# A change to a kernel

A Trainium2 kernel in raw Bass. Each change is traced through the code before it is run; then its result is given, and at the end why.

## The inputs

From the reference program:

~~~python
D_MODEL = 1024
BATCH = 1
SEQ = 512
DEPTH = 2
DEC_BATCH = 8
DEC_SEQ = 8
PAST_LEN = 4096
PAGE_SIZE = 128
HEAD_DIM = 64
H_A = 8
H_B = 8
H_C = D_MODEL // HEAD_DIM
D_A = H_A * HEAD_DIM
D_B = H_B * HEAD_DIM
D_C = H_C * HEAD_DIM
LORA_W = 64
LORA_A = 64
LORA_G = 128
RW_SPLITS = (D_A, 2 * D_A, 3 * D_A, 3 * D_A + LORA_W, 3 * D_A + LORA_W + LORA_A)
RW_COLS = 3 * D_A + LORA_W + LORA_A + LORA_G
FOX_COLS = 3 * D_B + H_B
EVEN_COLS = RW_COLS + FOX_COLS
ODD_COLS = 3 * D_C
D_FF = 4 * D_MODEL
DIL_PAIRS = ((128, 1), (512, 4), (2048, 16))
MAX_WINDOW = max(w for w, _ in DIL_PAIRS)
Q_BLOCK = 128
ROPE_THETA = 10000.0
NORM_EPS = 1e-6
LNX_EPS = 64e-5
ATTN_SCALE = HEAD_DIM ** -0.5
N_EVEN = (DEPTH + 1) // 2
N_ODD = DEPTH // 2
f32 = jnp.float32
kernel_name = "rwkv7_fox_dilated_hybrid_step"
~~~

The reference program's inputs, by name, type and shape:

~~~text
x_prompt: float32 [1, 512, 1024]
x_sample: float32 [8, 8, 1024]
cache_fox_k: float32 [1, 320, 128, 8, 64]
cache_fox_v: float32 [1, 320, 128, 8, 64]
cache_fox_logf: float32 [1, 320, 128, 8]
state_rwkv_wkv: float32 [1, 8, 8, 64, 64]
state_rwkv_shift: float32 [1, 8, 1792]
state_dil_k: float32 [1, 8, 2048, 16, 64]
state_dil_v: float32 [1, 8, 2048, 16, 64]
page_table: int32 [8, 32]
c_prompt: float32 [1, 1024]
c_sample: float32 [8, 1024]
ada_w: float32 [2, 2, 1024, 3072]
ada_b: float32 [2, 2, 3072]
norm_pre: float32 [2, 2, 1024]
norm_post: float32 [2, 2, 1024]
mlp_up: float32 [2, 1024, 4096]
mlp_down: float32 [2, 4096, 1024]
ev_w_in: float32 [1, 1024, 3336]
ev_w_out: float32 [1, 1024, 1024]
rw_mu: float32 [1, 1792]
rw_w0: float32 [1, 512]
rw_w2: float32 [1, 64, 512]
rw_a0: float32 [1, 512]
rw_a2: float32 [1, 64, 512]
rw_g2: float32 [1, 128, 512]
rw_k_k: float32 [1, 512]
rw_k_a: float32 [1, 512]
rw_r_k: float32 [1, 8, 64]
rw_lnx_w: float32 [1, 512]
rw_lnx_b: float32 [1, 512]
fox_b_f: float32 [1, 8]
od_w_in: float32 [1, 1024, 3072]
od_w_out: float32 [1, 1024, 1024]
~~~

## The kernel

This version passes the check below. Parts that the changes do not touch are left out, as marked.

~~~python
from contextlib import ExitStack
import numpy as np
import concourse.bass as bass
from concourse import mybir
P = 128
D = 1024
KC = D // P
NPR = 512
NSEQ, NNEW = 8, 8
NDEC = NSEQ * NNEW
TOK = NPR + NDEC
HALF = TOK // 2
NTILE = NPR // P
HD = 64
# ... lines 15 to 36 left out
def shape_constants():
    i = np.arange(P)
    a, b = i[:, None], i[None, :]
    one = lambda m: m.astype(np.float32)
# ... lines 41 to 53 left out
    seq, t = r // NNEW, r % NNEW
    upto8 = np.zeros((P, NDEC))
    upto8[:NDEC] = -1.0 * ((seq[:, None] == seq[None, :]) & (t[:, None] <= t[None, :]))
    common["upto8"] = upto8
    own = np.zeros((P, NSEQ))
    own[:NDEC] = seq[:, None] == np.arange(NSEQ)[None, :]
    common["own"] = own
    mask_new = np.zeros((P, NDEC))
# ... lines 62 to 75 stand in the diff
    rw["reset"] = reset
    odd = {}
    sw = np.zeros((P, P))
    for h in (0, HD):
        for e in range(HD // 2):
            sw[h + HD // 2 + e, h + e] = -1
            sw[h + e, h + HD // 2 + e] = 1
    odd["swap"] = sw
# ... lines 84 to 103 left out
    def pack(d):
        at, n = {}, 0
# ... lines 106 to 113 left out
class Steps:
    def __init__(self, eng, sem, start=0):
        self.eng, self.sem, self.base, self.n = eng, sem, start, 0
    def go(self, ins):
        self.n += 1
        return ins.then_inc(self.sem, 1)
# ... lines 120 to 124 left out
def build_trunk(nc, I, O):
# ... lines 126 to 128 left out
    def sem(name):
        count[0] += 1
        live.append(nc.alloc_semaphore(name=f"{name}_{count[0]}"))
        return live[-1]
# ... lines 133 to 137 left out
            def _(pool):
                nc.clear_and_free_semaphores(done)
    def recycling(f):
# ... lines 141 to 145 left out
    def sb(scope, name, shape, dt=F32):
        count[0] += 1
        return scope.enter_context(nc.sbuf_tensor(f"{name}_{count[0]}", shape, dt))
    bank = [top.enter_context(nc.psum_tensor(f"bank{i}", [P, 512], F32)) for i in range(8)]
    flat = lambda t: t[:, :, :].rearrange("p a b -> p (a b)")
    (at_c, _), (at_rw, _), (at_od, _) = shape_constants()
    width = lambda at: sum(n for _, n in at.values())
    xT = sb(top, "xT", [P, KC, TOK])
    hT = sb(top, "hT", [P, KC, TOK])
# ... lines 155 to 157 left out
    C = {k: cst[:, o:o + n] for k, (o, n) in at_c.items()}
# ... lines 159 to 170 left out
    ident = C["ident"]
# ... lines 172 to 201 left out
    def load_weights(eng, k, lo, hi):
        view, _, parts = segs[k]
        def one(i, s):
# ... lines 205 to 360 left out
                def _(pool):
                    pool.wait_ge(small_in, 16 * len(small))
                    for i in range(2):
                        nc.gpsimd.indirect_dma_start(lfp[i][:, :], None, lf_src, bass.IndirectOffsetOnAxis(ap=pt_col[:, i:i + 1], axis=0),
                                                     bounds_check=319, oob_is_err=False).then_inc(lf_in[i], 16)
# ... lines 366 to 439 left out
    def renorm(sub, add, whole=False):
# ... lines 441 to 524 left out
    def project_gated(k, rhs, sub, before=None):
# ... lines 526 to 560 left out
        _, n, parts = segs[k]
# ... lines 562 to 568 left out
                def one(i, s):
                    split(i, s + 1)
                    evacuate(i, s)
# ... lines 572 to 588 left out
                def _(sp):
                    if on_sp:
                        on_sp(sp)
                    stream(sp, k)
# ... lines 593 to 608 left out
                    def one(i, s):
                        room(i, s)
                        for c in range(KC):
                            last = chunk(s, c)
                        last.then_inc(unit_ok, 1)
# ... lines 614 to 662 left out
                def _(pool):
                    if on_pool:
                        on_pool(pool)
    def project_mixed(k, sub):
        project_gated(k, split_views(hT), sub, before=mixed_split())
# ... lines 668 to 705 left out
        for src, c0, n, rows in jobs:
# ... lines 707 to 749 left out
            def _(sp):
                store(sp, prompt_out.rearrange("(t p) n -> p t n", p=P), rows[:, 0:NTILE, :])
                store(sp, sample_out, rows[0:NDEC, NTILE, :])
    def attend_prompt(npairs, qT, kT, vrows, chunk0, bias_of, scope, S, PT, late_mask=None):
# ... lines 754 to 758 left out
        score_ok, add_ok, max_ok, exp_ok, inv_ok, dg_ok, pt_ok, ptc_ok, sum_ok, o_ok, oc_ok = (
            sem(n) for n in ("score_ok", "add_ok", "max_ok", "exp_ok", "inv_ok", "dg_ok", "pt_ok", "ptc_ok", "sum_ok", "o_ok", "oc_ok"))
# ... lines 761 to 883 left out
    def attend_past(nt, E, KR, VR, LEAD, chunk0, Q, KNEW, VNEW, load_k, load_v, bias_of, new_bias_of):
# ... lines 885 to 887 left out
        W = 64 * E
# ... lines 889 to 902 left out
        with ExitStack() as sc:
# ... lines 904 to 921 left out
            with nc.Block() as block:
                @block.sync
                def _(sp):
                    for t in range(NT_):
                        if t >= KR:
                            sp.wait_ge(kt_ok, (t - KR + 1) * E)
                        load_k(sp, t, K[t % KR], k_in[t % KR])
# ... lines 929 to 1039 left out
                def _(dve):
# ... lines 1041 to 1118 left out
                    for vb in range(2 * E):
                        nb = 4 // E
                        for half_ in range(E):
                            for hp in range(2):
                                c, col = chunk0 + 4 * half_, NPR + vb * nb * 8
                                src = bank[vb][64 * hp:64 * hp + 64, :].rearrange("d (b e j r) -> d e j b r", b=nb, e=E, j=4)[:, half_, :, :, 8 * hp:8 * hp + 8]
# ... lines 1125 to 1148 left out
    def fox(decay):
        with ExitStack() as outer:
# ... lines 1151 to 1155 left out
            with ExitStack() as sc:
# ... lines 1157 to 1164 left out
                f_mm, z_ok, e_ok, f_d = sem("f_mm"), sem("z_ok"), sem("e_ok"), sem("f_d")
# ... lines 1166 to 1201 left out
                def act_extra(act):
                    nc.scalar.copy(split_views(hT)[0], split_views(yT)[0]).then_inc(moved, 1)
                def dve_extra(dve):
                    nc.vector.tensor_copy(split_views(hT)[1], split_views(yT)[1]).then_inc(moved, 1)
# ... lines 1206 to 1209 left out
                    nc.vector.tensor_tensor(nbias[:, :, :, :].rearrange("p b h q -> p b h q"),
                                            bank[5][0:NDEC, 0:8].unsqueeze(1).unsqueeze(3).to_broadcast([NDEC, NSEQ, 8, 8]),
                                            C["mask_new"][0:NDEC, :].rearrange("p (b q) -> p b q", b=NSEQ).unsqueeze(2).to_broadcast([NDEC, NSEQ, 8, 8]),
                                            ALU.add).then_inc(new_c, 1)
                    nc.vector.tensor_copy(KNEW[:, :, :], qkvT[:, 4:8, NPR:TOK]).then_inc(new_c, 1)
# ... lines 1215 to 1222 left out
                    def _(dve):
                        nc.vector.memset(VNEW[NDEC:P, :], 0.0).then_inc(vn, 1)
                        nc.vector.tensor_copy(VNEW[0:NDEC, :], vrows[0:NDEC, 4, :]).then_inc(vn, 1)
                        dve.wait_ge(vn, 2)
# ... lines 1227 to 1229 left out
                with nc.Block() as block:
                    @block.tensor
                    def _(pe):
                        for h in range(8):
                            nc.tensor.matmul(bank[h][:, :], minus[:, h, :], ncum[:, :], start=True, stop=True).then_inc(nb_mm, 1)
                    @block.scalar
                    def _(act):
                        for h in range(0, 8, 2):
                            act.wait_ge(nb_mm, h + 1)
                            nc.scalar.copy(key_bias(h), bank[h][:, :]).then_inc(nb_out, 1)
                    @block.vector
                    def _(dve):
                        for h in range(1, 8, 2):
                            dve.wait_ge(nb_mm, h + 1)
                            nc.vector.tensor_copy(key_bias(h), bank[h][:, :]).then_inc(nb_out, 1)
                        dve.wait_ge(nb_out, 8)
# ... lines 1246 to 1249 left out
                    def _(sp):
                        all_stored(sp)
            def load_page(cache):
                src = I[cache][0].rearrange("n p h d -> n p (h d)")
                def load(sp, n, dst, done):
                    page = sp.value_load(pt_sb[0:1, n:n + 1], min_val=0, max_val=319)
                    sp.dma_start(dst[:, :], src[ds(page, 1), :, :].rearrange("a p n -> p (a n)")).then_inc(done, 16)
                return load
            def bias_of(vs, t0, n):
                v = decay[:, vs, :, t0:t0 + n].rearrange("p h t -> p t h")
                return v.unsqueeze(3).to_broadcast([P, n, 8, 8])
            attend_past(PAGES, 1, 8, 16, 2, 4, (QB, QH, QL), KNEW, VNEW, load_page("cache_fox_k"), load_page("cache_fox_v"), bias_of,
                        lambda s: nbias[:, s, :, :])
    def rwkv():
        with ExitStack() as sc:
            p = sb(sc, "p", [P, RWC, TOK])
            d = sb(sc, "d", [P, 12, TOK])
            e = sb(sc, "e", [P, 4, 2, TOK])
# ... lines 1268 to 1275 stand in the diff
            gT = yT
            cs = hT[:, 0:4, :]
            tmp = hT[:, 4:8, :]
            sh_in, rc_in, sh_t, sh_o, l_t, l_o = (sem(n) for n in ("sh_in", "rc_in", "sh_t", "sh_o", "l_t", "l_o"))
            dif, lerp, lst = sem("dif"), sem("lerp"), flat(bonus)[0:9, 0:RW_COLS]
            shrow = flat(hT)[0:NSEQ, 0:RW_COLS]
            dd = e[:, :, :, :].rearrange("p a b c -> p (a b) c")
            diff = lambda c: (d[:, c, :] if c < 12 else dd[:, c - 12, :])
            with nc.Block() as block:
# ... lines 1285 to 1302 left out
                def _(act):
                    act.wait_ge(l_t, 1)
                    for g in range(4):
                        n = 512 if g < 3 else 256
                        nc.scalar.copy(lst[:, g * 512:g * 512 + n], bank[1 + g][0:9, 0:n]).then_inc(l_o, 1)
                @block.vector
                def _(dve):
# ... lines 1310 to 1321 left out
                    for c in range(RWC):
                        nc.vector.scalar_tensor_tensor(p[:, c, :], diff(c), vec[:, V_MU + c:V_MU + c + 1], p[:, c, :], ALU.mult, ALU.add).then_inc(lerp, 1)
# ... lines 1324 to 1327 left out
            with nc.Block() as block:
                @block.sync
                def _(sp):
                    all_stored(sp)
                @block.scalar
                def _(act):
# ... lines 1334 to 1336 left out
                    for j, (kind, c) in enumerate(jobs):
                        act.wait_ge(lm, j + 1)
                        for h in range(2):
                            ps, cols = bank[2 * (j % 2) + h][:, 0:HALF], slice(h * HALF, (h + 1) * HALF)
# ... lines 1341 to 1348 left out
                def _(pe):
                    pe.wait_ge(th, 2)
                    for j, (kind, c) in enumerate(jobs):
# ... lines 1352 to 1354 left out
                        src = (tw, p[64:128, 12, :], tg)[kind]
# ... lines 1356 to 1359 left out
                def _(dve):
                    for c in range(4):
                        nc.vector.tensor_scalar(d[:, 4 + c, :], p[:, 4 + c, :], vec[:, V_KK + c:V_KK + c + 1], None, ALU.mult).then_inc(kk1, 1)
                    dve.wait_ge(kk1, 4)
                    nc.vector.tensor_tensor(e[:, :, 0, :], d[:, 4:8, :], d[:, 4:8, :], ALU.mult).then_inc(kk2, 1)
            def head_sums(src, sem_ok):
# ... lines 1366 to 1373 left out
            with nc.Block() as block:
                @block.tensor
                def _(pe):
                    head_sums(lambda c: e[:, c, 0, :], s1)(pe)
                    pe.wait_ge(b_in, 1)
                    pe.wait_ge(n1, 8)
                    head_sums(lambda c: bonus[:, c, :], bs)(pe)
                @block.scalar
                def _(act):
                    st = Steps(act, sa)
                    act.wait_ge(s1, 1)
                    for c, h, cols in halves:
                        nc.scalar.activation(e[:, c, 1, cols], bank[2 * c + h][:, 0:HALF], ACT.Sqrt).then_inc(n1, 1)
# ... lines 1387 to 1392 left out
                def _(dve):
# ... lines 1394 to 1410 left out
                    dve.sem_inc(b_in, 1)
                    st(nc.vector.tensor_tensor(d[:, 8:12, :], d[:, 8:12, :], d[:, 4:8, :], ALU.mult))
                    dve.wait_ge(sa, 3)
                    st.go(nc.vector.tensor_copy(pend[:, :, 0:8], e[:, :, 1, HD - 1:NPR:HD]))
                    st.go(nc.vector.tensor_copy(pend[:, :, 8:16], e[:, :, 1, NPR + NNEW - 1:TOK:NNEW]))
                    st.settle()
                    st.go(nc.vector.tensor_tensor(e[:, :, 1, :], e[:, :, 1, :], p[:, 0:4, :], ALU.mult))
# ... lines 1418 to 1597 stand in the diff
        pfl = flat(p)
        halves = env["halves"]
        s0T = pfl[:, 1024:3072].rearrange("p (a b v) -> p a b v", a=4, b=NSEQ)
        s0v = pfl[0:64, 3072:7168].rearrange("p (b h k) -> p b h k", b=NSEQ, h=8)
        vx = flat(d)[0:NDEC, 8 * TOK:8 * TOK + 1024].rearrange("p (m b v) -> p m b v", m=2, b=NSEQ)
        sxt = flat(d)[:, 8 * TOK + 1024:8 * TOK + 1536].rearrange("p (a m t) -> p a m t", a=4, m=2)
        cols = slice(NPR, TOK)
        s0_in, s0_t, s0_o, x_ok, x_o, r_ok, r_o, u_ok, u_o, y_ok, y_o = (
            sem(n) for n in ("s0_in", "s0_t", "s0_o", "x_ok", "x_o", "r_ok", "r_o", "u_ok", "u_o", "y_ok", "y_o"))
        v_ex, st_ok, st_a, st_o, f_t, f_o = (sem(n) for n in ("v_ex", "st_ok", "st_a", "st_o", "f_t", "f_o"))
        with nc.Block() as block:
            @block.sync
            def _(sp):
                sp.dma_start(s0v, I["state_rwkv_wkv"][0].rearrange("b h v k -> v b h k")).then_inc(s0_in, 16)
            @block.tensor
            def _(pe):
# ... lines 1614 to 1620 left out
                for h in range(8):
                    pr, hb = h // 2, slice(64 * (h % 2), 64 * (h % 2) + 64)
# ... lines 1623 to 1626 left out
                pe.wait_ge(x_o, 1)
# ... lines 1628 to 1630 left out
                pe.wait_ge(r_o, 1)
                for h in range(8):
                    hc = slice(h * 64, h * 64 + 64)
# ... lines 1634 to 1636 left out
                pe.wait_ge(r_o, 2)
                for h in range(8):
                    hc = slice(h * 64, h * 64 + 64)
# ... lines 1640 to 1642 left out
                for h in range(8):
                    pr, hb, hc = h // 2, slice(64 * (h % 2), 64 * (h % 2) + 64), slice(h * 64, h * 64 + 64)
# ... lines 1645 to 1647 left out
                last.then_inc(y_ok, 1)
                for h in range(8):
                    pr, hb, hc = h // 2, slice(64 * (h % 2), 64 * (h % 2) + 64), slice(h * 64, h * 64 + 64)
                    pe.wait_ge(v_ex, h + 1)
                    nc.tensor.matmul(bank[pr][hb, :], row[0:NDEC, 1, hc], vx[:, 0, :, :].rearrange("p b v -> p (b v)"), start=True, stop=False)
                    nc.tensor.matmul(bank[pr][hb, :], row[0:NDEC, 2, hc], vx[:, 1, :, :].rearrange("p b v -> p (b v)"), start=False, stop=True).then_inc(st_ok, 1)
# ... lines 1654 to 1666 left out
            def _(act):
                act.wait_ge(u_ok, 1)
                nc.scalar.mul(nU[0:NDEC, :], bank[7][0:NDEC, :], -1.0).then_inc(u_o, 1)
            @block.vector
            def _(dve):
# ... lines 1672 to 1683 left out
                for h in range(8):
                    hc = slice(h * 64, h * 64 + 64)
# ... lines 1686 to 1702 left out
        m_ok, sq, v_ok, sd_ok, fin = (sem(n) for n in ("m_ok", "sq", "v_ok", "sd_ok", "fin"))
# ... lines 1704 to 1707 left out
            def _(sp):
                store(sp, O["wkv_s"].rearrange("b h v k -> v b h k"), s0v)
                store(sp, O["wkv_p"].rearrange("h v k -> v h k"), rsb[0:64, :].rearrange("p (h k) -> p h k", h=8))
                all_stored(sp)
# ... lines 1712 to 1723 left out
            def _(act):
                act.wait_ge(v_ok, 1)
                for c, h, cs_ in halves:
                    nc.scalar.activation(z[:, c, cs_], bank[2 * c + h][:, 0:HALF], ACT.Sqrt, bias=eps_lnx, scale=1.0 / HD).then_inc(sd_ok, 1)
# ... lines 1728 to 1768 left out
                    def _(pool):
                        pool.wait_ge(oc_in, 16)
                        for c in range(16):
                            pool.wait_ge(sw_ok, c + 1)
                            nc.gpsimd.tensor_tensor(qkvT[:, c, :], qkvT[:, c, :], R["cos"], ALU.mult).then_inc(cos_ok, 1)
# ... lines 1774 to 1794 left out
                    def _(sp):
                        all_stored(sp)
# ... lines 1797 to 1801 left out
                    def _(dve):
                        nc.vector.tensor_copy(KNEW[:, :, :], qkvT[:, 8:16, NPR:TOK]).then_inc(nw, 1)
                        nc.vector.memset(VNEW[NDEC:P, :], 0.0).then_inc(nw, 1)
                        nc.vector.tensor_copy(VNEW[0:NDEC, :], vrows[0:NDEC, 4, :]).then_inc(nw, 1)
                        dve.wait_ge(nw, 3)
# ... lines 1807 to 1812 left out
                    def _(sp):
                        all_stored(sp)
# ... lines 1815 to 1842 left out
                def _(dve):
                    inverse(dve, std1, inv1)
                    add_chunks(dve, scaled, added)
                    dve.wait_ge(added, KC)
# ... lines 1847 to 1888 left out
def kernel(**inputs):
# ... lines 1890 to 1893 left out
    for name in _INS:
        a = np.ascontiguousarray(inputs[name])
        arrays[f"in_{name}"] = a
        ins[name] = nc.dram_tensor(f"in_{name}", a.shape, mybir.dt.from_np(a.dtype), kind="ExternalInput").ap()
    for name, (_, a) in zip(("cst_common", "cst_rwkv", "cst_odd"), shape_constants()):
        arrays[f"in_{name}"] = a
        ins[name] = nc.dram_tensor(f"in_{name}", a.shape, F32, kind="ExternalInput").ap()
    for name, shape, _ in _OUTS:
# ... lines 1902 to 1905 left out
~~~

## The check

Each version is built for the chip and then run in the instruction-level simulator with its race detector on. The run must end, and the outputs must be finite and agree with the reference within bounds. A version can fail by a data race, a semaphore race, a deadlock, NaN or inf, wrong values, a read of memory that it has not written, or a refusal by the build. The simulator fills memory that was never written with NaN and refuses most reads of bytes that still belong to an earlier tile.

## Change 1, to the kernel above

~~~diff
--- before.py
+++ after.py
@@ -62,14 +62,14 @@
     mask_new[:NDEC] = np.where((seq[:, None] == seq[None, :]) & (t[:, None] <= t[None, :]), 0, NEG)
     common["mask_new"] = mask_new
     rw = {}
+    c = np.arange(HD)[None, :]
+    a64 = a % HD
     for name, blk in (("64", 64), ("8", 8)):
-        same = a // blk == b // blk
-        strict, incl = one(same & (a < b)), one(same & (a <= b))
+        same = a64 // blk == c // blk
+        strict, incl = one(same & (a64 < c)), one(same & (a64 <= c))
         rw["mask" + name] = np.concatenate([strict, incl, strict, incl], 1)
-    level = []
-    for m in (1, 2, 4, 8, 16, 32):
-        level.append(one((a // (2 * m) == b // (2 * m)) & (a // m < b // m)))
-    rw["levels"] = np.concatenate(level, 1)
+    rw["levels"] = np.concatenate([one((a64 // (2 * m) == c // (2 * m)) & (a64 // m < c // m)) for m in (1, 2, 4, 8, 16, 32)], 1)
+    rw["id64"] = one(a64 == c)
     reset = np.ones((P, TOK))
     reset[:, 0:NPR:HD] = 0
     reset[:, NPR::NNEW] = 0
@@ -1268,8 +1268,10 @@
             bonus = sb(sc, "bonus", [P, 4, TOK])
             rc = sb(sc, "rc", [P, width(at_rw)])
             R = {k: rc[:, o:o + n] for k, (o, n) in at_rw.items()}
-            sT = sb(sc, "sT", [P, 4, 64])
-            sbd = sb(sc, "sbd", [P, 4, P])
+            S = [sb(sc, f"S{i}", [P, 4, 64]) for i in range(2)]
+            BT = [sb(sc, f"BT{i}", [P, 8, 64]) for i in range(2)]
+            PmT, E1 = (sb(sc, n, [P, 8, 64]) for n in ("PmT", "E1"))
+            sT = S[0]
             pend = sb(sc, "pend", [P, 4, 16])
             shT = sb(sc, "shT", [P, RWC, NSEQ])
             project_split(RWIN, split_views(hT), *scaled_copies(p))
@@ -1418,180 +1420,326 @@
                     st.go(nc.vector.tensor_tensor(e[:, :, 0, :], e[:, :, 0, :], d[:, 4:8, :], ALU.mult))
                     st.go(nc.vector.tensor_tensor(p[:, 4:8, :], p[:, 4:8, :], d[:, 0:4, :], ALU.mult))
                     st.go(nc.vector.tensor_tensor(d[:, 8:12, :], d[:, 8:12, :], d[:, 0:4, :], ALU.mult))
-                    st.go(nc.vector.memset(sbd[:, :, :], 0.0))
+                    st.go(nc.vector.memset(S[0][:, :, :], 0.0))
                     dve.wait_ge(bs, 1)
                     for c, h, cols in halves:
                         st.go(nc.vector.tensor_tensor(bonus[:, c, cols], bank[2 * c + h][:, 0:HALF], p[:, 8 + c, cols], ALU.mult))
                     st.settle()
             kdT, bdT, vT_ = p[:, 4:8, :], d[:, 8:12, :], p[:, 8:12, :]
-            dfl = flat(d)
-            am = dfl[:, 0:8 * 512].rearrange("p (h m t) -> p h m t", h=8, m=4)
-            pfl = flat(p)
-            XT = pfl[:, 0:1024].rearrange("p (h t) -> p h t", h=8)
-            X = pfl[:, 1024:2048].rearrange("p (h t) -> p h t", h=8)
-            hfl = flat(hT)
-            BT = hfl[:, 0:1024].rearrange("p (h t) -> p h t", h=8)
-            W = hfl[:, 1024:2048].rearrange("p (h t) -> p h t", h=8)
-            row = hfl[:, 2048:2048 + 1536].rearrange("p (m n) -> p m n", m=3)
-            rsb = hfl[:, 3584:4096]
-            nU = hfl[:, 4096:4608]
-            def tile_matrices(t):
-                n = P if t < NTILE else NDEC
-                cols = slice(t * P, t * P + n)
-                mask = R["mask64" if t < NTILE else "mask8"].rearrange("p (m t) -> p m t", m=4)[0:n, :, 0:n]
-                levels = 6 if t < NTILE else 3
-                lev = R["levels"].rearrange("p (l t) -> p l t", l=6)
-                r_t, r_o, m_ok, m_o, bt_ok, w_ok, w_o, z_ok, z_o, x1 = (
-                    sem(n_) for n_ in ("r_t", "r_o", "m_ok", "m_o", "bt_ok", "w_ok", "w_o", "z_ok", "z_o", "x1"))
-                Xn, XTn, BTn, Wn = (v[0:n, :, 0:n] for v in (X, XT, BT, W))
-                xt0 = sem("xt0")
-                def heads4(b):
-                    return b[0:n, 0:4 * n].rearrange("p (h t) -> p h t", h=4)
-                with nc.Block() as block:
-                    @block.tensor
-                    def _(pe):
-                        for m, src in enumerate((vT_, kdT, bdT)):
-                            for c in range(4):
-                                last = nc.tensor.transpose(bank[5 + m][0:n, c * P:(c + 1) * P], src[:, c, cols], ident)
+            dfl, pfl, hfl = flat(d), flat(p), flat(hT)
+            heads = lambda v: v.rearrange("p (h t) -> p h t", t=64)
+            ams = [dfl[:, 2048 * i:2048 * i + 2048].rearrange("p (h m t) -> p h m t", h=8, m=4) for i in range(2)]
+            R0 = dfl[:, 4096:4608]
+            XTs = [heads(pfl[:, 512 * i:512 * i + 512]) for i in range(2)]
+            X = heads(pfl[:, 1024:1536])
+            nU0, nH = pfl[:, 12 * TOK:12 * TOK + 512], pfl[:, 12 * TOK + 512:12 * TOK + 1024]
+            rows_ = [hfl[:, 2048 * i:2048 * i + 2048].rearrange("p (m n) -> p m n", m=4) for i in range(2)]
+            W = heads(hfl[:, 4096:4608])
+            lev = R["levels"].rearrange("p (l t) -> p l t", l=6)
+            LEVELS = [6] * NTILE + [3]
+            size = lambda t: P if t < NTILE else NDEC
+            chunks = lambda t: (0, 1) if t < NTILE else (0,)
+            part = lambda i: slice(64 * i, 64 * i + 64)
+            of_head = lambda h: slice(64 * h, 64 * h + 64)
+            cols_of_chunk = lambda t, q: slice(t * P + 64 * q, t * P + 64 * q + 64)
+            cols_of_tile = lambda t: slice(t * P, t * P + size(t))
+            r_t, r_o, m_ok, m_o, bt_ok, w_ok, w_o, z_ok, x_o, xt_o = (
+                sem(n) for n in ("r_t", "r_o", "m_ok", "m_o", "bt_ok", "w_ok", "w_o", "z_ok", "x_o", "xt_o"))
+            rr, ro, uu, uo, hh, ho, pm_ok, pm_o, e_ok, e_o, s_ok, s_o, y_ok, y_o, c_ok, o_ok = (
+                sem(n) for n in ("rr", "ro", "uu", "uo", "hh", "ho", "pm_ok", "pm_o", "e_ok", "e_o", "s_ok", "s_o", "y_ok", "y_o", "c_ok", "o_ok"))
+            with nc.Block() as block:
+                @block.tensor
+                def _(pe):
+                    def turn_row(t, m):
+                        b = bank[4 + m] if t == 0 else bank[3]
+                        if t and m:
+                            pe.wait_ge(r_o, 4 * t + m)
+                        for c in range(4):
+                            v = e[:, c, 0, cols_of_tile(t)] if m == 3 else (vT_, kdT, bdT)[m][:, c, cols_of_tile(t)]
+                            last = nc.tensor.transpose(b[0:size(t), c * P:(c + 1) * P], v, ident)
                         last.then_inc(r_t, 1)
+                    def matrices(t):
+                        for half in range(2):
+                            if t and half == 0:
+                                pe.wait_ge(w_o, 5 * t)
+                                pe.wait_ge(x_o, 11 * t)
+                            if half == 1:
+                                pe.wait_ge(r_o, 4 * t + 4)
+                            for pr in (2 * half, 2 * half + 1):
+                                for j, v in enumerate((kdT, bdT)):
+                                    for q, hp in ((0, 0), (1, 1), (0, 1), (1, 0)):
+                                        if q in chunks(t):
+                                            at = 256 * (pr % 2) + 128 * j
+                                            last = nc.tensor.matmul(bank[2 * half + hp][part(q), at:at + 128].rearrange("p (m t) -> p m t", m=2),
+                                                                    v[part(hp), pr, cols_of_chunk(t, q)], e[part(hp), pr, :, cols_of_chunk(t, q)],
+                                                                    start=True, stop=True)
+                            last.then_inc(m_ok, 1)
+                            pe.wait_ge(m_ok, 2 * t + half + 1)
+                    def each(t):
                         for h in range(8):
-                            pr, hb = h // 2, 64 * (h % 2)
-                            if h >= 4:
-                                pe.wait_ge(m_o, h - 3)
-                            o = bank[h % 4][0:n, 0:4 * n].rearrange("p (m t) -> p m t", m=4)
-                            nc.tensor.matmul(o[:, 0:2, :], kdT[hb:hb + 64, pr, cols], e[hb:hb + 64, pr, :, cols], start=True, stop=True)
-                            nc.tensor.matmul(o[:, 2:4, :], bdT[hb:hb + 64, pr, cols], e[hb:hb + 64, pr, :, cols], start=True, stop=True).then_inc(m_ok, 1)
-                        pe.wait_ge(m_o, 8)
-                        for l in range(levels):
-                            pe.wait_ge(bt_ok, l + 1)
-                            for g in range(2):
-                                if l:
-                                    pe.wait_ge(x1, 2 * l + g - 1)
-                                for h in range(4 * g, 4 * g + 4):
-                                    last = nc.tensor.matmul(heads4(bank[g])[:, h % 4, :], BTn[:, h, :], ident[0:n, 0:n] if l == 0 else Xn[:, h, :],
-                                                            start=True, stop=True)
-                                last.then_inc(w_ok, 1)
-                            for g in range(2 if l else 0):
-                                pe.wait_ge(w_o, 2 * l + g - 1)
-                                if l < levels - 1:
-                                    for h in range(4 * g, 4 * g + 4):
-                                        nc.tensor.matmul(heads4(bank[2 + g])[:, h % 4, :], XTn[:, h, :], Wn[:, h, :], start=True, stop=True)
-                                for h in range(4 * g, 4 * g + 4):
-                                    last = nc.tensor.matmul(heads4(bank[4 + g])[:, h % 4, :], Wn[:, h, :], XTn[:, h, :], start=True, stop=True)
-                                last.then_inc(z_ok, 1)
-                    @block.scalar
-                    def _(act):
-                        act.wait_ge(r_t, 1)
-                        for m in range(3):
-                            nc.scalar.copy(row[0:n, m, :], bank[5 + m][0:n, :]).then_inc(r_o, 1)
-                        for l in range(1, levels):
-                            for g in range(2):
-                                act.wait_ge(w_ok, 2 * l + g + 1)
-                                nc.scalar.copy(Wn[:, 4 * g:4 * g + 4, :], heads4(bank[g])).then_inc(w_o, 1)
-                    @block.vector
-                    def _(dve):
-                        for h in range(8):
-                            dve.wait_ge(m_ok, h + 1)
-                            nc.vector.tensor_tensor(am[0:n, h, :, 0:n], bank[h % 4][0:n, 0:4 * n].rearrange("p (m t) -> p m t", m=4), mask,
-                                                    ALU.mult).then_inc(m_o, 1)
-                        dve.wait_ge(m_o, 8)
-                        dve.wait_ge(r_o, 3)
-                        nc.vector.memset(hfl[:, 3584:4608], 0.0).then_inc(m_o, 1)
-                        def factor(l):
-                            if l:
-                                dve.wait_ge(w_ok, 2 * l)
-                            nc.vector.tensor_tensor(BTn, am[0:n, :, 2, 0:n], lev[0:n, l, 0:n].unsqueeze(1).to_broadcast([n, 8, n]), ALU.mult).then_inc(bt_ok, 1)
-                        factor(0)
-                        dve.wait_ge(bt_ok, 1)
-                        nc.vector.tensor_tensor(XTn, ident[0:n, 0:n].unsqueeze(1).to_broadcast([n, 8, n]), BTn, ALU.subtract).then_inc(xt0, 1)
-                        dve.wait_ge(xt0, 1)
-                        factor(1)
-                        for g in range(2):
-                            nc.vector.tensor_tensor(Xn[:, 4 * g:4 * g + 4, :], ident[0:n, 0:n].unsqueeze(1).to_broadcast([n, 4, n]),
-                                                    heads4(bank[g]), ALU.subtract).then_inc(x1, 1)
-                        for l in range(1, levels):
-                            if l + 1 < levels:
-                                factor(l + 1)
-                            for g in range(2):
-                                dve.wait_ge(z_ok, 2 * l + g - 1)
-                                dve.wait_ge(x1, 2 * l + g - 1)
-                                for v, b in ((Xn, 2), (XTn, 4))[l == levels - 1:]:
-                                    last = nc.vector.tensor_tensor(v[:, 4 * g:4 * g + 4, :], v[:, 4 * g:4 * g + 4, :], heads4(bank[b + g]), ALU.subtract)
-                                last.then_inc(x1, 1)
-                        dve.wait_ge(x1, 2 * levels)
-                        dve.wait_ge(m_o, 9)
-            def prompt_chunks(t):
-                rr, ro, uu, uo, ss, so, yy, yo = (sem(n) for n in ("rr", "ro", "uu", "uo", "ss", "so", "yy", "yo"))
-                s1_ = sem("s1_")
-                with nc.Block() as block:
-                    @block.tensor
-                    def _(pe):
-                        for q in range(2):
-                            r = slice(64 * q, 64 * q + 64)
-                            cols = slice(t * P + 64 * q, t * P + 64 * q + 64)
-                            if q:
-                                pe.wait_ge(so, 2)
-                                pe.wait_ge(ro, 1)
-                                pe.wait_ge(uo, 1)
-                            for pr in range(4):
-                                nc.tensor.matmul(bank[4 * q][r, pr * P:(pr + 1) * P], e[:, pr, 0, cols], sbd[:, pr, :], start=True, stop=False,
-                                                 skip_group_check=True)
-                                for h in (2 * pr, 2 * pr + 1):
-                                    last = nc.tensor.matmul(bank[4 * q][r, h * 64:h * 64 + 64], am[:, h, 0, r], row[:, 0, h * 64:h * 64 + 64],
-                                                            start=False, stop=True, skip_group_check=True)
-                            last.then_inc(rr, 1)
-                            pe.wait_ge(ro, q + 1)
-                            for h in range(8):
-                                last = nc.tensor.matmul(bank[4 * q + 1][r, h * 64:h * 64 + 64], XT[:, h, r], rsb[:, h * 64:h * 64 + 64], start=True, stop=True)
-                            last.then_inc(uu, 1)
-                            pe.wait_ge(uo, q + 1)
-                            for h in range(8):
-                                pr, hb, hc = h // 2, slice(64 * (h % 2), 64 * (h % 2) + 64), slice(h * 64, h * 64 + 64)
-                                nc.tensor.matmul(bank[4 * q + 2][hb, pr * 64:pr * 64 + 64], row[r, 1, hc], row[r, 0, hc], start=True, stop=False)
-                                last = nc.tensor.matmul(bank[4 * q + 2][hb, pr * 64:pr * 64 + 64], row[r, 2, hc], nU[r, hc], start=False, stop=True)
-                            last.then_inc(ss, 1)
-                            for h in range(8):
-                                pr, hb, hc = h // 2, slice(64 * (h % 2), 64 * (h % 2) + 64), slice(h * 64, h * 64 + 64)
-                                if h % 2 == 0:
-                                    nc.tensor.matmul(bank[4 * q + 3][:, pr * 64:pr * 64 + 64], sbd[:, pr, :], e[:, pr, 1, cols], start=True, stop=False,
-                                                     skip_group_check=True)
-                                o = bank[4 * q + 3][hb, pr * 64:pr * 64 + 64]
-                                nc.tensor.matmul(o, row[:, 0, hc], am[:, h, 1, r], start=False, stop=False, skip_group_check=True)
-                                last = nc.tensor.matmul(o, nU[:, hc], am[:, h, 3, r], start=False, stop=True, skip_group_check=True)
-                            last.then_inc(yy, 1)
-                    @block.scalar
-                    def _(act):
-                        for q in range(2):
-                            act.wait_ge(uu, q + 1)
-                            nc.scalar.mul(nU[64 * q:64 * q + 64, :], bank[4 * q + 1][64 * q:64 * q + 64, :], -1.0).then_inc(uo, 1)
-                    @block.vector
-                    def _(dve):
-                        for q in range(2):
-                            cols = slice(t * P + 64 * q, t * P + 64 * q + 64)
-                            dve.wait_ge(rr, q + 1)
-                            nc.vector.tensor_copy(rsb[64 * q:64 * q + 64, :], bank[4 * q][64 * q:64 * q + 64, :]).then_inc(ro, 1)
-                            dve.wait_ge(yy, q + 1)
-                            blocks = [slice(0, 64), slice(64, 128)]
-                            for hb in blocks:
-                                nc.vector.tensor_tensor(sbd[hb, :, hb], bank[4 * q + 2][hb, 0:256].rearrange("p (a v) -> p a v", a=4), sbd[hb, :, hb],
-                                                        ALU.add).then_inc(s1_, 1)
-                            dve.wait_ge(s1_, 2 * q + 2)
-                            for hb in blocks:
-                                nc.vector.tensor_tensor(sbd[hb, :, hb], sbd[hb, :, hb], pend[hb, :, 2 * t + q:2 * t + q + 1].to_broadcast([64, 4, 64]),
-                                                        ALU.mult).then_inc(so, 1)
-                            if t == NTILE - 1 and q == 1:
-                                dve.wait_ge(so, 4)
-                                for hb in blocks:
-                                    nc.vector.tensor_copy(sT[hb, :, :], sbd[hb, :, hb]).then_inc(so, 1)
-                            nc.vector.tensor_copy(e[:, :, 0, cols], bank[4 * q + 3][:, 0:256].rearrange("p (a v) -> p a v", a=4)).then_inc(yo, 1)
-                        dve.wait_ge(yo, 2)
-                        dve.wait_ge(so, 6 if t == NTILE - 1 else 4)
-            def prompt_tile(t):
-                tile_matrices(t)
-                prompt_chunks(t)
-            for t in range(NTILE):
-                recycling(prompt_tile)(t)
-            recycling(tile_matrices)(NTILE)
+                            for q in chunks(t):
+                                yield h, part(q), of_head(h)
+                    def level_w(t, l):
+                        pe.wait_ge(bt_ok, 6 * t + l + 1)
+                        if l:
+                            pe.wait_ge(x_o, 11 * t + 2 * l - 1)
+                        for h, r, hc in each(t):
+                            last = nc.tensor.matmul(bank[0][r, hc], BT[l % 2][r, h, :], R["id64"][r, :] if l == 0 else X[r, h, :], start=True, stop=True)
+                        last.then_inc(w_ok, 1)
+                    def level_z(t, l):
+                        XT = XTs[t % 2]
+                        pe.wait_ge(w_o, 5 * t + l)
+                        if l >= 2:
+                            pe.wait_ge(x_o, 11 * t + 2 * l)
+                        if l < LEVELS[t] - 1:
+                            for h, r, hc in each(t):
+                                last = nc.tensor.matmul(bank[1][r, hc], XT[r, h, :], W[r, h, :], start=True, stop=True)
+                            last.then_inc(z_ok, 1)
+                        for h, r, hc in each(t):
+                            last = nc.tensor.matmul(bank[2][r, hc], W[r, h, :], XT[r, h, :], start=True, stop=True)
+                        last.then_inc(z_ok, 1)
+                    def first_sums(t):
+                        am, row = ams[t % 2], rows_[t % 2]
+                        pe.wait_ge(m_o, 4 * t + 4)
+                        if t:
+                            pe.wait_ge(pm_o, t)
+                        for h, r, hc in each(t):
+                            last = nc.tensor.matmul(bank[4][r, hc], am[r, h, 0, :], row[r, 0, hc], start=True, stop=True)
+                        last.then_inc(rr, 1)
+                    def solved(t):
+                        XT, row = XTs[t % 2], rows_[t % 2]
+                        pe.wait_ge(x_o, 11 * t + 10)
+                        if t:
+                            pe.wait_ge(y_o, t)
+                        for h, r, hc in each(t):
+                            last = nc.tensor.matmul(bank[6][r, hc], XT[r, h, :], row[r, 3, hc], start=True, stop=True)
+                        last.then_inc(hh, 1)
+                        pe.wait_ge(ro, t + 1)
+                        if t:
+                            pe.wait_ge(e_o, t)
+                        for h, r, hc in each(t):
+                            last = nc.tensor.matmul(bank[5][r, hc], XT[r, h, :], R0[r, hc], start=True, stop=True)
+                        last.then_inc(uu, 1)
+                    def pairs(q):
+                        for pr in range(4):
+                            for hp in range(2):
+                                yield pr, part(hp), 2 * pr + hp, of_head(2 * pr + hp), of_head(2 * pr + q), of_head(4 * q + pr)
+                    def step_matrix(t, q):
+                        row, r = rows_[t % 2], part(q)
+                        pe.wait_ge(ho, t + 1)
+                        if q:
+                            pe.wait_ge(pm_ok, 2 * t + 1)
+                        for pr, to, h, hc, pq, qp in pairs(q):
+                            last = nc.tensor.matmul(bank[4][to, pq], nH[r, hc], row[r, 2, hc], start=True, stop=True)
+                        last.then_inc(pm_ok, 1)
+                    def read_vectors(t, q):
+                        am, r = ams[t % 2], part(q)
+                        pe.wait_ge(uo, t + 1)
+                        if q:
+                            pe.wait_ge(e_ok, 2 * t + 1)
+                        for pr, to, h, hc, pq, qp in pairs(q):
+                            last = nc.tensor.matmul(bank[5][to, pq], nH[r, hc], am[r, h, 3, :], start=True, stop=True)
+                        last.then_inc(e_ok, 1)
+                    def added_state(t, q):
+                        row, r = rows_[t % 2], part(q)
+                        if q:
+                            pe.wait_ge(c_ok, 2 * t + 1)
+                        elif t:
+                            pe.wait_ge(s_o, 2 * t)
+                        for pr, to, h, hc, pq, qp in pairs(q):
+                            nc.tensor.matmul(bank[7][to, qp], row[r, 1, hc], row[r, 0, hc], start=True, stop=False, skip_group_check=True)
+                        for pr, to, h, hc, pq, qp in pairs(q):
+                            last = nc.tensor.matmul(bank[7][to, qp], row[r, 2, hc], nU0[r, hc], start=False, stop=False, skip_group_check=True)
+                        last.then_inc(c_ok, 1)
+                    def own_output(t, q):
+                        am, row, r = ams[t % 2], rows_[t % 2], part(q)
+                        if q:
+                            pe.wait_ge(o_ok, 2 * t + 1)
+                        for pr, to, h, hc, pq, qp in pairs(q):
+                            nc.tensor.matmul(bank[6][to, pq], row[r, 0, hc], am[r, h, 1, :], start=True, stop=False, skip_group_check=True)
+                        for pr, to, h, hc, pq, qp in pairs(q):
+                            last = nc.tensor.matmul(bank[6][to, pq], nU0[r, hc], am[r, h, 3, :], start=False, stop=False, skip_group_check=True)
+                        last.then_inc(o_ok, 1)
+                    def step_state(t, q):
+                        if q == 0:
+                            pe.wait_ge(pm_o, t + 1)
+                            pe.wait_ge(c_ok, 2 * t + 2)
+                        else:
+                            pe.wait_ge(s_o, 2 * t + 1)
+                        for pr in range(4):
+                            for hp in range(2):
+                                last = nc.tensor.matmul(bank[7][part(hp), of_head(4 * q + pr)], PmT[part(hp), 2 * pr + q, :], S[q][part(hp), pr, :],
+                                                        start=False, stop=True, skip_group_check=True)
+                        last.then_inc(s_ok, 1)
+                    def read_state(t, q):
+                        if q == 0:
+                            pe.wait_ge(e_o, t + 1)
+                            pe.wait_ge(o_ok, 2 * t + 2)
+                        for pr in range(4):
+                            for hp in range(2):
+                                last = nc.tensor.matmul(bank[6][part(hp), of_head(2 * pr + q)], S[q][part(hp), pr, :], E1[part(hp), 2 * pr + q, :],
+                                                        start=False, stop=True, skip_group_check=True)
+                        if q:
+                            last.then_inc(y_ok, 1)
+                    for m in range(4):
+                        turn_row(0, m)
+                    matrices(0)
+                    for t in range(NTILE + 1):
+                        if t:
+                            first_sums(t - 1)
+                            solved(t - 1)
+                        level_w(t, 0)
+                        level_w(t, 1)
+                        if t:
+                            step_matrix(t - 1, 0)
+                        level_z(t, 1)
+                        if t:
+                            step_matrix(t - 1, 1)
+                        level_w(t, 2)
+                        if t:
+                            read_vectors(t - 1, 0)
+                            added_state(t - 1, 0)
+                        level_z(t, 2)
+                        if t:
+                            read_vectors(t - 1, 1)
+                            added_state(t - 1, 1)
+                        if t < NTILE:
+                            level_w(t, 3)
+                        if t:
+                            own_output(t - 1, 0)
+                        if t < NTILE:
+                            level_z(t, 3)
+                        if t:
+                            own_output(t - 1, 1)
+                        if t < NTILE:
+                            level_w(t, 4)
+                            turn_row(t + 1, 0)
+                        if t:
+                            step_state(t - 1, 0)
+                        if t < NTILE:
+                            level_z(t, 4)
+                            turn_row(t + 1, 1)
+                        if t:
+                            read_state(t - 1, 0)
+                            step_state(t - 1, 1)
+                        if t < NTILE:
+                            level_w(t, 5)
+                            turn_row(t + 1, 2)
+                        if t:
+                            read_state(t - 1, 1)
+                        if t < NTILE:
+                            level_z(t, 5)
+                            turn_row(t + 1, 3)
+                            matrices(t + 1)
+                @block.scalar
+                def _(act):
+                    def row_out(t, m):
+                        act.wait_ge(r_t, 4 * t + m + 1)
+                        b = bank[4 + m] if t == 0 else bank[3]
+                        nc.scalar.copy(rows_[t % 2][0:size(t), m, :], b[0:size(t), :]).then_inc(r_o, 1)
+                    def w_out(t, l):
+                        n = size(t)
+                        act.wait_ge(w_ok, 6 * t + l + 1)
+                        nc.scalar.copy(W[0:n, :, :], heads(bank[0][0:n, :])).then_inc(w_o, 1)
+                    for m in range(4):
+                        row_out(0, m)
+                    for t in range(NTILE + 1):
+                        if t:
+                            act.wait_ge(rr, t)
+                            nc.scalar.copy(R0, bank[4][:, :]).then_inc(ro, 1)
+                            act.wait_ge(hh, t)
+                            nc.scalar.mul(nH, bank[6][:, :], -1.0).then_inc(ho, 1)
+                            act.wait_ge(uu, t)
+                            nc.scalar.mul(nU0, bank[5][:, :], -1.0).then_inc(uo, 1)
+                        w_out(t, 1)
+                        w_out(t, 2)
+                        if t < NTILE:
+                            w_out(t, 3)
+                            w_out(t, 4)
+                            row_out(t + 1, 0)
+                            row_out(t + 1, 1)
+                            w_out(t, 5)
+                            row_out(t + 1, 2)
+                        if t:
+                            act.wait_ge(y_ok, t)
+                            nc.scalar.copy(e[:, :, 0, cols_of_tile(t - 1)], bank[6][:, :].rearrange("p (a n) -> p a n", a=4)).then_inc(y_o, 1)
+                        if t < NTILE:
+                            row_out(t + 1, 3)
+                @block.vector
+                def _(dve):
+                    def masked(t):
+                        n = size(t)
+                        mask = R["mask64" if t < NTILE else "mask8"][0:n, :].unsqueeze(1).to_broadcast([n, 2, 256])
+                        for b in range(4):
+                            h0 = 4 * (b // 2) + b % 2
+                            dve.wait_ge(m_ok, 2 * t + b // 2 + 1)
+                            nc.vector.tensor_tensor(ams[t % 2][0:n, h0:h0 + 3:2, :, :].rearrange("p h m t -> p h (m t)"),
+                                                    bank[b][0:n, :].rearrange("p (h m) -> p h m", h=2), mask, ALU.mult).then_inc(m_o, 1)
+                        dve.wait_ge(m_o, 4 * t + 4)
+                    def factor(t, l):
+                        n = size(t)
+                        if l >= 2:
+                            dve.wait_ge(w_ok, 6 * t + l - 1)
+                        nc.vector.tensor_tensor(BT[l % 2][0:n, :, :], ams[t % 2][0:n, :, 2, :], lev[0:n, l, :].unsqueeze(1).to_broadcast([n, 8, 64]),
+                                                ALU.mult).then_inc(bt_ok, 1)
+                    def start(t):
+                        n = size(t)
+                        unit = R["id64"][0:n, :].unsqueeze(1)
+                        factor(t, 0)
+                        dve.wait_ge(bt_ok, 6 * t + 1)
+                        nc.vector.tensor_tensor(XTs[t % 2][0:n, :, :], unit.to_broadcast([n, 8, 64]), BT[0][0:n, :, :], ALU.subtract).then_inc(xt_o, 1)
+                        factor(t, 1)
+                        dve.wait_ge(xt_o, t + 1)
+                        dve.wait_ge(w_ok, 6 * t + 1)
+                        nc.vector.tensor_tensor(X[0:n, :, :], unit.to_broadcast([n, 8, 64]), heads(bank[0][0:n, :]), ALU.subtract).then_inc(x_o, 1)
+                    def update(t, l):
+                        n = size(t)
+                        z, x = 9 * t + 2 * l - 2, 11 * t + 2 * l - 1
+                        if l < LEVELS[t] - 1:
+                            dve.wait_ge(z_ok, z + 1)
+                            dve.wait_ge(x_o, x)
+                            nc.vector.tensor_tensor(X[0:n, :, :], X[0:n, :, :], heads(bank[1][0:n, :]), ALU.subtract).then_inc(x_o, 1)
+                            z, x = z + 1, x + 1
+                        XT = XTs[t % 2][0:n, :, :]
+                        dve.wait_ge(z_ok, z + 1)
+                        dve.wait_ge(x_o, x)
+                        nc.vector.tensor_tensor(XT, XT, heads(bank[2][0:n, :]), ALU.subtract).then_inc(x_o, 1)
+                    def new_state(t, q):
+                        dve.wait_ge(s_ok, 2 * t + q + 1)
+                        nc.vector.tensor_tensor(S[1 - q][:, :, :], bank[7][:, 256 * q:256 * q + 256].rearrange("p (a v) -> p a v", a=4),
+                                                pend[:, :, 2 * t + q:2 * t + q + 1].to_broadcast([P, 4, 64]), ALU.mult).then_inc(s_o, 1)
+                    for t in range(NTILE + 1):
+                        masked(t)
+                        start(t)
+                        factor(t, 2)
+                        update(t, 1)
+                        if t:
+                            dve.wait_ge(pm_ok, 2 * t)
+                            nc.vector.tensor_tensor(PmT[:, :, :], heads(bank[4][:, :]), R["id64"].unsqueeze(1).to_broadcast([P, 8, 64]),
+                                                    ALU.add).then_inc(pm_o, 1)
+                        if t < NTILE:
+                            factor(t, 3)
+                        update(t, 2)
+                        if t:
+                            dve.wait_ge(e_ok, 2 * t)
+                            nc.vector.tensor_tensor(E1[:, :, :].rearrange("p (a q) t -> p a (q t)", a=4), bank[5][:, :].rearrange("p (a n) -> p a n", a=4),
+                                                    e[:, :, 1, cols_of_tile(t - 1)], ALU.add).then_inc(e_o, 1)
+                        if t < NTILE:
+                            factor(t, 4)
+                            update(t, 3)
+                            factor(t, 5)
+                        if t:
+                            new_state(t - 1, 0)
+                        if t < NTILE:
+                            update(t, 4)
+                        if t:
+                            new_state(t - 1, 1)
+                        if t < NTILE:
+                            update(t, 5)
+                    dve.wait_ge(x_o, 11 * NTILE + 4)
+                    dve.wait_ge(s_o, 2 * NTILE)
+            am, row, XT = ams[0], rows_[0], XTs[0]
+            rsb, nU = hfl[:, 3584:4096], hfl[:, 4096:4608]
             sample_chunks(locals())
     def sample_chunks(env):
         p, d, e, bonus, am, XT, row, rsb, nU, sT, pend = (env[k] for k in ("p", "d", "e", "bonus", "am", "XT", "row", "rsb", "nU", "sT", "pend"))
~~~

### Trace

1. Hunks in order.
- Constants: `mask64`, `mask8`, `levels` shrink to 64 columns per block; `id64` is new.
- Buffers: `sT` and `sbd` go; `S[2]`, `BT[2]`, `PmT`, `E1` come, and `sT = S[0]`.
- The `memset` of `sbd` becomes one of `S[0]`.
- Per-tile blocks with fresh semaphores become one block over tiles 0..4. Its semaphores only count up: `r_t, r_o, m_ok, m_o, bt_ok, w_ok, w_o, z_ok, x_o, xt_o` and a second set. Banks 0-3 hold matrices and inversion, 4-7 the recurrence.
- Aliases: `ams`, `R0` in `d`; `XTs`, `X`, `nU0`, `nH` in `p`; `rows_`, `W` in `hT`.

2. Aliases. `ams` ends at 4096 and `R0` at 4608 = 8·576, where `bdT` begins. `X` ends at 1536, below `kdT` at 4·576 = 2304. `nU0` and `nH` fill 6912..7936 of 8064, if RWC is 14 as `p[64:128, 12, :]` and the 256-wide last group suggest. `W` ends at 4608 = 8·576. These ranges do not collide.

3. Constants. Does every read have a writer? `id64` is put into `rw`, and `R` is built from `at_rw`. The packing lines are left out, but `R` is made for every key. `mask64` is 256 wide and is broadcast to [n,2,256], against `p h (m t)` with 4·64. Shapes agree.

4. Row tiles. `matrices` writes `bank[2 * half + hp]` from `v[part(hp), ...]`, so each bank sees only one row tile in that function. `each` puts row tile r on output partitions r, which are different quadrants. `step_matrix` with q = 1 waits `pm_ok` before changing row tile in bank 4. No PE collision is found there.

5. Tile 0, start-up. PE issues four `turn_row` into banks 4-7 and `matrices(0)` half 0, where `if t and half == 0` is skipped. Half 1 waits `r_o` ≥ 4; ACT's `row_out(0, 0..3)` supplies 4. `m_ok` reaches 2 and `masked(0)` brings `m_o` to 4.

6. Tile 0, `start(0)`. `factor(0,0)` gives `bt_ok` = 1. The XT subtract ends `.then_inc(xt_o, 1)`, so `xt_o` = 1 and `x_o` stays 0. `factor(0,1)` gives `bt_ok` = 2. PE `level_w(0,0)` waits `bt_ok` ≥ 1 and gives `w_ok` = 1. The X subtract waits `w_ok` ≥ 1 and gives `x_o` = 1.

7. Level 1. `level_w(0,1)` waits `bt_ok` ≥ 2 and `x_o` ≥ 11·0+1 = 1, both met, and gives `w_ok` = 2. ACT's `w_out(0,1)` gives `w_o` = 1. `level_z(0,1)` waits `w_o` ≥ 1, skips the `l >= 2` wait and increments twice: `z_ok` = 2. DVE runs `factor(0,2)` (`w_ok` ≥ 1, `bt_ok` = 3), then `update(0,1)` with z = 0, x = 1: it waits `z_ok` ≥ 1 and `x_o` ≥ 1, and X gives `x_o` = 2. With z = 1, x = 2, XT gives `x_o` = 3.

8. Level 2. `level_w(0,2)` waits `bt_ok` ≥ 3 and `x_o` ≥ 3, both met: `w_ok` = 3, and ACT gives `w_o` = 2. Then `level_z(0,2)` has `if l >= 2: pe.wait_ge(x_o, 11 * t + 2 * l)`, that is `x_o` ≥ 4. Who makes the fourth increment? `x_o` is raised in two places only: once in `start`, and in `update`. After `update(0,1)` it stands at 3.

9. The next raise is `update(0,2)`, first operation: z = 9·0+2 = 2, so `dve.wait_ge(z_ok, z + 1)` needs `z_ok` ≥ 3. `z_ok` is raised only in `level_z`, and stands at 2 after `level_z(0,1)`. The third raise is the one inside `level_z(0,2)`, behind the wait of step 8. DVE before it, `factor(0,3)`, waits `w_ok` ≥ 2 and does pass, but touches only `bt_ok`. So PE waits for DVE and DVE for PE.

10. Could the counts be read another way? Per full tile `x_o` rises 1 (start) + 2·4 (l = 1..4) + 1 (l = 5) = 10, while the code strides by 11: `matrices(1)` waits `x_o` ≥ 11 and `update(1,1)` begins with x = 12. The PE waits fit a version in which `start` raises `x_o` twice; here the XT subtract raises `xt_o`. The `2 * l` wait and the stride of 11 both ask for one increment that no printed instruction makes. The names are created by `sem(n)` in this block and no other engine raises `x_o`: ACT has `r_o, w_o, ro, ho, uo, y_o`. The cycle closes.

11. A later place, accumulation. `added_state` issues eight `start=True` matmuls into bank 7, four column groups per partition half, then a second loop with `start=False`. The Trainium skill's PSUM page states that a `first_mm` matmul clears the written bits over the whole 2 KiB bank in the quadrants it writes. So pr = 1 clears the bits of pr = 0, and after the first loop only pr = 3 keeps its bits; the `nU0` products for pr = 0..2 overwrite the k·v products. With q = 1 the `start=True` matmuls also clear q = 0's columns, so `step_state(t, 0)` overwrites them. `own_output` in bank 6 repeats the pattern. That would give finite wrong values, were it reached. It belongs to tile 0's recurrence, issued in loop trip t = 1, after the point of step 8.

12. Before the stall, is there a race? `W` is rewritten by `w_out(0,2)` after `w_ok` ≥ 3, and that matmul follows `level_z(0,1)` in PE's program order, which the TensorE page says is also completion order. Bank 0 is rewritten by `level_w(0,2)` after `x_o` ≥ 3, which follows `z_ok`, and that follows `w_o` ≥ 1, so ACT's read is done. DVE's bank 0 read ended at `x_o` = 1. `BT[0]` is rewritten by `factor(0,2)` after `w_ok` ≥ 1 and, in `start`, after `xt_o` ≥ 1. No unordered pair is found up to there.

13. Weighing. The stall at `level_z(0,2)` is certain on every schedule and comes in the first trip; the lost PSUM sums lie behind it. The forecast is a deadlock, with PE waiting `x_o` ≥ 4 at 3 and DVE waiting `z_ok` ≥ 3 at 2.

Verdict before the run: it deadlocks (chance of passing: 2 in 100).

### Result

The version deadlocked.

~~~text
DeadlockException: Deadlock detected!
simulate(): machine quiescent with 52 timeline(s) still parked — deadlock:
  core 0 I-20513: parked on SemWait { wait: SyncWait { sync_type: semaphore, id: 138, ant_name: Some("x_o_270"), wait_mode: sem_ge_imm, wait_value: Some(4), wait_reg: None }, receive_overhead_ns: 29 }
  core 0 I-22524: parked on SemWait { wait: SyncWait { sync_type: semaphore, id: 135, ant_name: Some("w_ok_267"), wait_mode: sem_ge_imm, wait_value: Some(4), wait_reg: None }, receive_overhead_ns: 8 }
[cut]
~~~

## Trying a fix

Steps 8 to 10 found this stall. The message's wait value 4 on x_o_270 is PE's `2 * l` wait at l = 2, where only 3 was raised. Value 4 on w_ok_267 fits `w_out(0, 3)` or `factor(0, 5)`, both behind that PE wait; the rest is cut. The repair must use 10 increments per tile throughout. Step 11's lost sums need one clearing matmul per output half.

~~~diff
--- before.py
+++ after.py
@@ -1463,5 +1463,5 @@
                             if t and half == 0:
                                 pe.wait_ge(w_o, 5 * t)
-                                pe.wait_ge(x_o, 11 * t)
+                                pe.wait_ge(x_o, 10 * t)
                             if half == 1:
                                 pe.wait_ge(r_o, 4 * t + 4)
@@ -1483,5 +1483,5 @@
                         pe.wait_ge(bt_ok, 6 * t + l + 1)
                         if l:
-                            pe.wait_ge(x_o, 11 * t + 2 * l - 1)
+                            pe.wait_ge(x_o, 10 * t + 2 * l - 1)
                         for h, r, hc in each(t):
                             last = nc.tensor.matmul(bank[0][r, hc], BT[l % 2][r, h, :], R["id64"][r, :] if l == 0 else X[r, h, :], start=True, stop=True)
@@ -1491,5 +1491,5 @@
                         pe.wait_ge(w_o, 5 * t + l)
                         if l >= 2:
-                            pe.wait_ge(x_o, 11 * t + 2 * l)
+                            pe.wait_ge(x_o, 10 * t + 2 * l - 1)
                         if l < LEVELS[t] - 1:
                             for h, r, hc in each(t):
@@ -1509,5 +1509,5 @@
                     def solved(t):
                         XT, row = XTs[t % 2], rows_[t % 2]
-                        pe.wait_ge(x_o, 11 * t + 10)
+                        pe.wait_ge(x_o, 10 * t + 10)
                         if t:
                             pe.wait_ge(y_o, t)
@@ -1548,5 +1548,5 @@
                             pe.wait_ge(s_o, 2 * t)
                         for pr, to, h, hc, pq, qp in pairs(q):
-                            nc.tensor.matmul(bank[7][to, qp], row[r, 1, hc], row[r, 0, hc], start=True, stop=False, skip_group_check=True)
+                            nc.tensor.matmul(bank[7][to, qp], row[r, 1, hc], row[r, 0, hc], start=q == 0 and pr == 0, stop=False, skip_group_check=True)
                         for pr, to, h, hc, pq, qp in pairs(q):
                             last = nc.tensor.matmul(bank[7][to, qp], row[r, 2, hc], nU0[r, hc], start=False, stop=False, skip_group_check=True)
@@ -1557,5 +1557,5 @@
                             pe.wait_ge(o_ok, 2 * t + 1)
                         for pr, to, h, hc, pq, qp in pairs(q):
-                            nc.tensor.matmul(bank[6][to, pq], row[r, 0, hc], am[r, h, 1, :], start=True, stop=False, skip_group_check=True)
+                            nc.tensor.matmul(bank[6][to, pq], row[r, 0, hc], am[r, h, 1, :], start=q == 0 and pr == 0, stop=False, skip_group_check=True)
                         for pr, to, h, hc, pq, qp in pairs(q):
                             last = nc.tensor.matmul(bank[6][to, pq], nU0[r, hc], am[r, h, 3, :], start=False, stop=False, skip_group_check=True)
@@ -1695,5 +1695,5 @@
                     def update(t, l):
                         n = size(t)
-                        z, x = 9 * t + 2 * l - 2, 11 * t + 2 * l - 1
+                        z, x = 9 * t + 2 * l - 2, 10 * t + 2 * l - 1
                         if l < LEVELS[t] - 1:
                             dve.wait_ge(z_ok, z + 1)
@@ -1737,5 +1737,5 @@
                         if t < NTILE:
                             update(t, 5)
-                    dve.wait_ge(x_o, 11 * NTILE + 4)
+                    dve.wait_ge(x_o, 10 * NTILE + 4)
                     dve.wait_ge(s_o, 2 * NTILE)
             am, row, XT = ams[0], rows_[0], XTs[0]
~~~

Start gives 1, levels 1 to 4 give 8 and level 5 gives 1, so every full tile raises `x_o` by 10 and the last tile ends at 44. All waits then name a printed increment. In banks 6 and 7 the first matmul of each half clears the bits, and later column groups overwrite once, then add. The risk is a simulator that clears a narrower region, or a hidden fault in left-out lines; the other counts agree. Chance of passing: 77 in 100.

The patched version passed the check.

The run confirms the patched version as a whole; no run tested the stride or the PSUM flags alone, and it was not run on a chip. It cures the stall. `factor(0, 5)` is a false reading: DVE is still at `update(0, 2)`, before `factor(0, 5)`; `w_out(0, 3)` fits. `level_w` could wait `10 * t + 2 * l - 2` from l = 2 on, since it reads X and not XT.

## Why change 1 failed

A wait is met only if enough increments come from instructions that do not themselves stand behind it. The rule follows from the code's counted waits. The old per-tile block was protected by fresh semaphores and its own `x1` counts. Correcting `level_z` alone would not do: `matrices(1)` would still ask for 11 after 10 raises (not run). A chip would hang too, since the fourth raise stands behind the wait for it.

The trace in hindsight. The forecast was right, and steps 8 and 9 decided it with the right values. Step 10 holds two false phrases. The first is "The PE waits fit a version in which `start` raises `x_o` twice". With two raises a full tile would give 11, while `solved` waits `11 * t + 10`, which at tile 0 is the true count of 10; `level_w(0, 1)` waiting 1 would not cover X either, because the XT subtract comes first. The second is "one increment that no printed instruction makes": as step 9 says, `update(0, 2)` makes the fourth raise, and the fault is that it stands behind the wait. Step 2 called RWC = 14 conditional; `RW_COLS` = 1792 = 14·128 bears it out. The accumulation fault of step 11 was not reached in the failing run, so no run shows it alone. The patched version does not have it: `start=q == 0 and pr == 0` leaves one clearing matmul per partition half.

To carry over. When per-tile semaphores become counters that run across tiles, recount the increments per tile and per level, and compare each wait's offset and stride with them, noting any increment that goes to another semaphore.
